# A change to a kernel

A Trainium2 kernel in raw Bass. Each change is traced through the code before it is run; then its result is given, and at the end why.

## The inputs

From the reference program:

~~~python
D_MODEL = 2048
BATCH = 1
SEQ = 1024
DEPTH = 2
CHUNK = 64
WINDOW = 128
WINDOW_CHUNKS = WINDOW // CHUNK
HEAD_DIM = 64
N_Q_HEADS = 16
N_KV_HEADS = 2
Q_PER_KV = N_Q_HEADS // N_KV_HEADS
D_ATTN = N_Q_HEADS * HEAD_DIM
D_KV = N_KV_HEADS * HEAD_DIM
D_RNN = 1024
N_RNN_BLOCKS = 16
RNN_BLOCK = D_RNN // N_RNN_BLOCKS
D_MIX = D_ATTN + D_RNN
D_IN = D_ATTN + 2 * D_KV + D_ATTN + D_RNN + D_RNN
CONV_WIDTH = 4
LRU_C = 8.0
ROPE_THETA = 10000.0
EPS = 1e-6
NEG_INF = -1e30
kernel_name = "hymba_swa_sink_rglru_hybrid"
_drawn_inputs = setup_inputs
def setup_inputs(seed: int = 0) -> dict:
    key = jax.random.key(seed)
    ks = jax.random.split(key, 16)
    f32 = jnp.float32
    x = jax.random.normal(ks[0], (BATCH, SEQ, D_MODEL), f32)
    norm_gain = 1.0 + 0.01 * jax.random.normal(ks[1], (DEPTH, D_MODEL), f32)
    w_in = jax.random.normal(ks[2], (DEPTH, D_MODEL, D_IN), f32) * D_MODEL ** -0.5
    conv_w = jax.random.normal(ks[3], (DEPTH, CONV_WIDTH, D_RNN), f32) * CONV_WIDTH ** -0.5
    conv_b = 0.01 * jax.random.normal(ks[4], (DEPTH, D_RNN), f32)
    w_rgate = jax.random.normal(ks[5], (DEPTH, N_RNN_BLOCKS, RNN_BLOCK, RNN_BLOCK), f32) * RNN_BLOCK ** -0.5
    b_rgate = 0.01 * jax.random.normal(ks[6], (DEPTH, D_RNN), f32)
    w_igate = jax.random.normal(ks[7], (DEPTH, N_RNN_BLOCKS, RNN_BLOCK, RNN_BLOCK), f32) * RNN_BLOCK ** -0.5
    b_igate = 0.01 * jax.random.normal(ks[8], (DEPTH, D_RNN), f32)
    a_c = jax.random.uniform(ks[9], (DEPTH, D_RNN), f32, minval=0.9, maxval=0.999)
    a0 = a_c ** (1.0 / LRU_C)
    lru_param = jnp.log(a0) - jnp.log1p(-a0)
    sinks = jax.random.normal(ks[10], (DEPTH, N_Q_HEADS), f32)
    w_out = jax.random.normal(ks[11], (DEPTH, D_MIX, D_MODEL), f32) * D_MIX ** -0.5
    final_gain = 1.0 + 0.01 * jax.random.normal(ks[12], (D_MODEL,), f32)
    return {"x": x, "norm_gain": norm_gain, "w_in": w_in, "conv_w": conv_w, "conv_b": conv_b,
            "w_rgate": w_rgate, "b_rgate": b_rgate, "w_igate": w_igate, "b_igate": b_igate,
            "lru_param": lru_param, "sinks": sinks, "w_out": w_out, "final_gain": final_gain}
def setup_inputs(seed=0):
    import zlib
    import numpy as np
    out = dict(_drawn_inputs(seed))
    spreads = {}
    factors = {'norm_gain': 8.0,
     'b_rgate': 8.0,
     'b_igate': 8.0,
     'sinks': 8.0,
     'final_gain': 33.621,
     'conv_b': 3.488}
    for name, (base, spread) in spreads.items():
        noise = np.random.default_rng([zlib.crc32(name.encode()), seed]).standard_normal(out[name].shape)
        drawn = base * np.exp(spread * noise) if base else spread * noise
        out[name] = __import__('jax').numpy.asarray(drawn.astype(out[name].dtype))
    for name, factor in factors.items():
        out[name] = (out[name] * factor).astype(out[name].dtype)
    return out
~~~

## The kernel

This version passes the check below. Parts that the changes do not touch are left out, as marked.

~~~python
from contextlib import ExitStack
import numpy as np
import concourse.bass as bass
from concourse import mybir
F32 = mybir.dt.float32
F32R = mybir.dt.float32r
ALU = mybir.AluOpType
ACT = mybir.ActivationFunctionType
AX_X = mybir.AxisListType.X
P = 128
DEPTH = 2
D = 2048
SEQ = 1024
TOK = 512
HALVES = SEQ // TOK
HD = 64
CH = 64
NCH = TOK // CH
KT = D // P
AT = 8
RT = 8
NKV = 2
TPK = AT // NKV
CW = 4
GW = 256
KU = 2
UPG = KT // KU
PG = 17
OG = 8
SLOTS = (PG + OG) * UPG
UNITS = DEPTH * SLOTS
TOTAL = HALVES * UNITS
RING = 4
AHEAD = RING - 1
STORES_A = ((0, 2), (4, 6), (8, 10), (12, 14))
STORES_S = ((2, 4), (6, 8), (10, 12), (14, 15), (15, 16))
STORES_W = ((0, 4), (4, 8), (8, 12), (12, 16))
NS = 14
LAST = HALVES - 1
SQ_AT = [0, 0, 1, 2, 2, 3, 4, 4, 5, 6, 6, 7, 8, 8, 9, 10]
XH_AT = [0, 0, 0, 0, 1, 1, 3, 3, 4, 5, 6, 7, 8, 8, 9, 10]
SETUP_AT = 20
GRING = 2
EPS = 1e-6
NEG = -1e30
O0 = PG * UPG
TILES = 2 * (PG + OG)
GROUPS = [("kv", 0), *(("q", g) for g in range(4)), ("xr", 0), ("gr", 0), ("xr", 1), ("ga", 0), ("xr", 2),
          ("ga", 1), ("xr", 3), ("ga", 2), ("ga", 3), ("gr", 1), ("gr", 2), ("gr", 3),
          *(("o", g) for g in range(OG))]
STREAM = [(g, j) for j in range(5) for g in range(2)] + [(g, j) for g in range(2) for j in range(5, UPG)]
STREAM += [(g, j) for g in range(2, PG + OG) for j in range(UPG)]
X_EARLY = 8
def tile_of(what, t):
    return 2 * GROUPS.index((what, t // 2)) + t % 2
def slot_of(what, t):
    return STREAM.index((GROUPS.index((what, t // 2)), UPG - 1)) + 1
SS = (11, 2)
KV_EV = 13
VT_TR = 18
Q_EV = 16
NB = NCH * NKV
S0 = [31 + 22 * b // 5 for b in range(NB)]
R0 = [slot_of("xr", j) + 6 * (j % 2) for j in range(RT)]
MS = 129
TAB_LD = 70
XQ = 166
XS = O0 + (OG - 1) * UPG + 1
GATES = [(what, 2 * g + m) for what, g in GROUPS if what in ("ga", "gr") for m in range(2)]
G0 = [slot_of(*gate) + 2 * (gate[1] % 2) for gate in GATES]
G1 = [max(G0[n] + 2, R0[t] + 10 if what == "gr" else 0) for n, (what, t) in enumerate(GATES)]
EV_K, EV_V = 0, 1
C_GAIN, C_SINK, C_CW, C_CB, C_BR, C_BI, C_LAM, NPAR = 0, 16, 24, 56, 64, 72, 80, 88
def build(nc, xt, w, gates, par, fgain, cossin, ident, out):
    with ExitStack() as ctx:
        def sb(name, shape, dt=F32):
            return ctx.enter_context(nc.sbuf_tensor(name, [P, *shape], dt))
        def sem(name):
            return ctx.enter_context(nc.semaphore(name))
# ... lines 80 to 82 left out
        q = sb("q", [AT, TOK])
        wraw = sb("wraw", [RING, KU * GW])
        wcut = sb("wcut", [RING, 2, KU * GW], F32R)
        kpad = sb("kpad", [2 * NKV, CH + TOK])
        vfeat = sb("vfeat", [CH + TOK])
        vtok = sb("vtok", [NCH, P])
        tab = sb("tab", [2, TOK])
        xcut = sb("xcut", [2, TOK], F32R)
        rstd = sb("rstd", [TOK])
        gy = sb("gy", [2, TOK])
        gt = sb("gt", [TOK])
        prob = sb("prob", [TPK, P])
        probT = sb("probT", [TPK, P])
# ... lines 96 to 102 left out
        khist = sb("khist", [DEPTH, CH])
# ... lines 104 to 110 left out
        mask = sb("mask", [CH])
        eps = sb("eps", [2])
        stat = sb("stat", [4, TPK])
        sp = sb("sp", [6, DEPTH, RT])
        decay4 = sb("decay4", [DEPTH, RT])
        r_in, i_in = sqr[:, 0, :], sqr[:, 1, :]
        rout = mu
        proj = [ctx.enter_context(nc.psum_tensor(f"proj{i}", [P, TOK], F32)) for i in range(4)]
        ps_s = ctx.enter_context(nc.psum_tensor("ps_s", [P, TPK, P], F32))
        ps_t = ctx.enter_context(nc.psum_tensor("ps_t", [P, TPK, P], F32))
        ps_v = ctx.enter_context(nc.psum_tensor("ps_v", [P, TPK, CH], F32))
        ps_g = ctx.enter_context(nc.psum_tensor("ps_g", [P, TOK], F32))
        ps_ss = ps_t[:, :, :].rearrange("p a b -> p (a b)")
        w_in = [sem(f"w_in{i}") for i in range(RING)]
# ... lines 125 to 147 left out
        cross_done = sem("cross_done")
        vtok_done = sem("vtok_done")
        gt_done = sem("gt_done")
        exp_done = sem("exp_done")
        pt_done = sem("pt_done")
        attn_done = sem("attn_done")
# ... lines 154 to 167 left out
        k_done = sem("k_done")
# ... lines 169 to 179 left out
        pool_set = sem("pool_set")
# ... lines 181 to 184 left out
        def at_unit(h, l, s):
            return h * UNITS + (l * SLOTS + s + 1)
        def at_evac(h, l, t):
            return h * (DEPTH * TILES) + (l * TILES + t + 5)
        def at_op(h, l, mix, k):
            return h * (DEPTH * 2 * KT) + (l * 2 * KT + mix * KT + k + 1)
        def at_acc(h, n):
            return h * (3 * KT - 2) - max(h - 1, 0) * X_EARLY + n - (X_EARLY if h else 0)
        def at_sq(h, n):
            return h * (3 * KT) - max(h - 1, 0) * X_EARLY + n - (X_EARLY if h else 0)
        def bank_of(l, tile):
            return proj[2 * ((l * (PG + OG) + tile // 2) % 2) + tile % 2]
        def per_layer(h, l, count, n):
            return h * (DEPTH * count) + (l * count + n)
        def x_sem(k):
            return x_in[KT // 2] if k == 1 else x_in[k // 2]
        @block.sync
        def _(sp_):
            def x_load(h, i):
                if i == 0:
                    for k in range(2):
                        sp_.dma_start(mixed[:, k, :], xt[h, :, k, :]).then_inc(x_sem(k), 16)
                else:
                    sp_.dma_start(mixed[:, 2 * i:2 * i + 2, :], xt[h, :, 2 * i:2 * i + 2, :]).then_inc(x_in[i], 16)
            sp_.dma_start(mixed[:, 0, :], xt[0, :, 0, :]).then_inc(x_sem(0), 16)
            sp_.dma_start(wraw[:, 0, :], w[0, 0]).then_inc(w_in[0], 16)
            sp_.dma_start(mixed[:, 1, :], xt[0, :, 1, :]).then_inc(x_sem(1), 16)
            sp_.dma_start(wraw[:, 1, :], w[0, 1]).then_inc(w_in[1], 16)
            x_load(0, 1)
            for u in (2, 3):
                sp_.dma_start(wraw[:, u, :], w[0, u]).then_inc(w_in[u], 16)
            for i in range(2, KT // 2):
                x_load(0, i)
            for h in range(HALVES):
                for l in range(DEPTH):
                    for s in range(SLOTS):
                        u = h * UNITS + l * SLOTS + s
                        if u + RING < TOTAL:
                            sp_.wait_ge(w_lo, u + 1)
                            ahead = (u + RING) % UNITS
                            sp_.dma_start(wraw[:, u % RING, :],
                                          w[ahead // SLOTS, ahead % SLOTS]).then_inc(w_in[u % RING], 16)
                        if l == 0 and s in (4, TAB_LD):
                            sp_.wait_ge(q_done, per_layer(h, s // TAB_LD, AT, 1))
                            sp_.dma_start(tab[:, 0, :], cossin[0, h]).then_inc(tab_in, 16)
                            sp_.dma_start(tab[:, 1, :], cossin[1, h]).then_inc(tab_in, 16)
                        if l == 0 and s == 60:
                            if h > 0:
                                sp_.wait_ge(out_done_s, 16 * len(STORES_W) * h)
                            sp_.dma_start(x[:, :, :], xt[h]).then_inc(xres_in, 16)
                        for a, b in STORES_W:
                            if h > 0 and l == 0 and s == NS + 2 * b:
                                sp_.wait_ge(scaled, (h - 1) * KT + b)
                                sp_.dma_start(out[h - 1, :, a:b, :], x[:, a:b, :]).then_inc(out_done_s, 16)
                        if s + 8 in R0:
                            j = R0.index(s + 8)
                            n = l * RT + j
                            sp_.wait_ge(gw_lo, h * (2 * DEPTH * RT) + (2 * n + 2))
                            sp_.dma_start(gw[:, n % GRING, :, :], gates[l, j]).then_inc(gw_in[n % GRING], 16)
                        if l == 1 and s == O0 + 12 and h < LAST:
                            sp_.wait_ge(op_lo, at_op(h, 1, 1, KT - 1))
                            for i in range(KT // 2):
                                x_load(h + 1, i)
            for a, b in STORES_S:
                sp_.wait_ge(scaled, LAST * KT + b)
                sp_.dma_start(out[LAST, :, a:b, :], x[:, a:b, :]).then_inc(out_done_s, 16)
            sp_.wait_ge(out_done_s, 16 * (LAST * len(STORES_W) + len(STORES_S)))
        @block.gpsimd
        def _(pool):
            pool.memset(gwcut[:, :, :, :].bitcast(F32), 0.0).then_inc(pool_set, 1)
            pool.memset(ones[:, :], 1.0).then_inc(pool_set, 1)
            pool.memset(khist[:, :, :], 0.0).then_inc(pool_set, 1)
            pool.memset(vhist[:, :, :], 0.0).then_inc(pool_set, 1)
            pool.memset(kpad[:, :, :], 0.0).then_inc(pool_set, 1)
            pool.wait_ge(pool_set, 5)
        @block.tensor
        def _(pe):
            pe.sem_inc(s_done, 1)
            pe.sem_inc(vt_done, 1)
            pe.sem_inc(g_done, 2 * GRING)
            def unit(h, l, s):
                u = l * SLOTS + s
                g, j = STREAM[s]
                if s == 0:
                    pe.wait_ge(evac, h * (DEPTH * TILES) + (l * TILES + 2))
                pe.wait_ge(w_lo, h * UNITS + (u + 1))
                for kk in range(KU):
# ... lines 272 to 274 left out
                    for m in range(2):
                        bank = proj[2 * ((l * (PG + OG) + g) % 2) + m]
                        c = kk * GW + m * P
                        for n, (a, b) in enumerate(((0, 0), (0, 1), (1, 0))):
                            if (kk, m, n) == (KU - 1, 1, 2) and s + 1 < SLOTS and STREAM[s + 1][1] == 0:
                                pe.wait_ge(evac, h * (DEPTH * TILES) + (l * TILES + 2 * STREAM[s + 1][0] + 2))
                            last = pe.matmul(bank[:, :], wcut[:, u % RING, a, c:c + P], operand[:, k, b, :],
                                             start=(k == 0 and n == 0), stop=(k == KT - 1 and n == 2))
                last.then_inc(unit_done, 1)
            def sum_of_squares(h, n):
                pe.wait_ge(acc_done, at_acc(h, KT * (n + 1)))
                if h == 0 and n == 0:
                    pe.wait_ge(par_in, 32)
                    pe.wait_ge(pool_set, 5)
                if n:
                    pe.wait_ge(pt_done, per_layer(h, n - 1, NB, NB))
                pe.matmul(ps_ss, ones[:, :], acc[:, :], start=True, stop=True).then_inc(ss_done, 1)
            def last_sum_of_squares(h):
                pe.wait_ge(acc_done, at_acc(h, KT * (DEPTH + 1) - 2))
                pe.wait_ge(pt_done, per_layer(h, DEPTH - 1, NB, NB))
                pe.matmul(ps_ss, ones[:, :], acc[:, :], start=True, stop=False)
                for k in (KT - 2, KT - 1):
                    pe.wait_ge(sq_done, at_sq(h, KT * DEPTH + k + 1))
                    last = pe.matmul(ps_ss, ones[:, :], sqr[:, k % 2, :], start=False, stop=k == KT - 1)
                last.then_inc(ss_done, 1)
            def v_transposes(h, l, i):
                if i == 0:
                    pe.wait_ge(k_done, per_layer(h, l, 5, 5))
                    pe.wait_ge(cross_done, per_layer(h, l, 2, 2))
                    pe.wait_ge(evac, at_evac(h, l, EV_V))
                else:
                    pe.wait_ge(vtok_done, per_layer(h, l, 2, i))
                for c in range(4):
                    t0 = CH * (4 * i + c)
                    last = pe.transpose(ps_t[:, c, :], vfeat[:, t0:t0 + P], idn[:, :])
                last.then_inc(vt_done, 1)
            def scores(h, l, b):
                kv, c = b // NCH, b % NCH
                if c == 0:
                    pe.wait_ge(q_done, per_layer(h, l, AT, TPK * (kv + 1)) + 1)
                if b > 0:
                    pe.wait_ge(exp_done, per_layer(h, l, (TPK + 1) * NB, (TPK + 1) * b))
                for t in range(TPK):
                    for odd in range(2):
                        last = pe.matmul(ps_s[HD * odd:HD * odd + HD, t, :],
                                         q[:, TPK * kv + t, CH * c:CH * c + CH],
                                         kpad[:, 2 * kv + odd, CH * c:CH * c + P], start=True, stop=True)
                last.then_inc(s_done, 1)
            def prob_transposes(h, l, b):
                pe.wait_ge(p_done, per_layer(h, l, NB, b + 1))
                if b > 0:
                    pe.wait_ge(pt_done, per_layer(h, l, NB, b))
                else:
                    pe.wait_ge(vtok_done, per_layer(h, l, 2, 2))
                for t in range(TPK):
                    last = pe.transpose(ps_t[:, t, :], prob[:, t, :], idn[:, :])
                last.then_inc(t_done, 1)
            def values(h, l, b):
                kv, c = b // NCH, b % NCH
                pe.wait_ge(pt_done, per_layer(h, l, NB, b + 1))
                if b > 0:
                    pe.wait_ge(attn_done, per_layer(h, l, NB, b))
                for odd in range(2):
                    last = pe.matmul(ps_v[HD * odd:HD * odd + HD, :, :], vtok[:, c, HD * kv:HD * kv + HD],
                                     probT[:, :, HD * odd:HD * odd + HD], start=True, stop=True)
                last.then_inc(v_done, 1)
            def gate(h, l, j, which):
                n = l * RT + j
                if which == 0:
                    pe.wait_ge(xc_lo, per_layer(h, l, RT, j + 1))
                    pe.wait_ge(gw_lo, h * (2 * DEPTH * RT) + (2 * n + 2 + 2 * GRING))
                    if j > 0:
                        pe.wait_ge(i_done, per_layer(h, l, RT, j))
                else:
                    pe.wait_ge(r_done, per_layer(h, l, RT, j + 1))
                for i, (a, b) in enumerate(((0, 0), (0, 1), (1, 0))):
                    last = pe.matmul(ps_g[:, :], gwcut[:, a, which, :], xcut[:, b, :],
                                     start=i == 0, stop=i == 2)
                last.then_inc(g_done, 1)
            for h in range(HALVES):
                for l in range(DEPTH):
                    for s in range(SLOTS):
# ... lines 357 to 361 left out
                        if s in (VT_TR, VT_TR + 2):
                            v_transposes(h, l, (s - VT_TR) // 2)
                        for b in range(NB):
                            if s == S0[b] + 4:
                                prob_transposes(h, l, b)
                            if s == S0[b] + 6:
                                values(h, l, b)
                        if s in S0:
                            scores(h, l, S0.index(s))
                        for j in range(RT):
                            if s in (R0[j] + 3, R0[j] + 4):
                                gate(h, l, j, s - R0[j] - 3)
            last_sum_of_squares(LAST)
        @block.scalar
        def _(act):
            def weight_hi(u):
                act.wait_ge(w_in[u % RING], 16 * (u // RING + 1))
                if u >= RING:
                    act.wait_ge(unit_done, u - RING + 1)
                act.activation(wcut[:, u % RING, 0, :], wraw[:, u % RING, :], ACT.Copy).then_inc(w_hi, 1)
            def x_hi(h, l, k):
                if l == 1:
# ... lines 384 to 391 left out
            def mixed_hi(h, l, k):
                n = GATES.index(("ga", k) if k < AT else ("gr", k - AT))
                act.wait_ge(mixed_done, per_layer(h, l, KT, n + 1))
                act.wait_ge(unit_done, at_unit(h, l, O0 - UPG + k // KU))
                act.activation(operand[:, k, 0, :], mixed[:, k, :], ACT.Copy).then_inc(op_hi, 1)
# ... lines 397 to 410 left out
            def gain(h, k):
                act.wait_ge(sq_done, at_sq(h, DEPTH * KT + k + 1))
                act.activation(x[:, k, :], x[:, k, :], ACT.Copy, scale=fg[:, k:k + 1]).then_inc(gained, 1)
            def early_square(h, k):
                act.wait_ge(x_sem(k), 16 * (h + 2))
                if k == 0:
                    act.wait_ge(mixed_done, per_layer(h, DEPTH - 1, KT, KT))
                if k > 2:
                    act.wait_ge(early_acc, h * (X_EARLY - 1) + (k - 2))
                to = gt[:, :] if k == 0 else gy[:, k % 2, :]
                act.activation(to, mixed[:, k, :], ACT.Square).then_inc(early_sq, 1)
            def root(h, n):
                act.wait_ge(ss_done, h * 3 + n + 1)
                if n == DEPTH:
                    act.wait_ge(scan_done, per_layer(h, 1, RT, RT))
                to = rout if n == DEPTH else rstd
                act.activation(to[:, :], ps_ss, ACT.Sqrt, scale=1.0 / D, bias=eps[:, 0:1]).then_inc(root_done, 1)
            def shift(h, l, n, tile):
                act.wait_ge(unit_done, at_unit(h, l, STREAM.index((tile // 2, UPG - 1))))
                if n == 1:
                    act.wait_ge(k_done, per_layer(h, l, 5, 4))
                if n > 1:
                    act.wait_ge(q_done, per_layer(h, l, AT, n - 1) + 1)
                for quad in range(4):
                    src, dst = 32 * quad, 32 * (quad ^ 1)
                    act.activation(gy[dst:dst + 32, 1, :], bank_of(l, tile)[src:src + 32, :],
                                   ACT.Copy).then_inc(shift_done, 1)
            def key_cross(h, l):
                act.wait_ge(k_done, per_layer(h, l, 5, 4))
                for kv in range(NKV):
                    a, b = HD * kv, HD * (1 - kv)
                    act.activation(kpad[b:b + HD, NKV * kv + 1 - kv, :],
                                   kpad[a:a + HD, NKV * kv + kv, :], ACT.Copy).then_inc(cross_done, 1)
            def v_copy(h, l, i):
                act.wait_ge(vt_done, per_layer(h, l, 2, i + 1) + 1)
                act.activation(vtok[:, 4 * i:4 * i + 4, :], ps_t[:, :, :], ACT.Copy, scale=0.5).then_inc(vtok_done, 1)
            def gate_tanh(h, l, n):
                act.wait_ge(evac, at_evac(h, l, tile_of(*GATES[n])))
                if n:
                    act.wait_ge(gate_done, per_layer(h, l, KT, n))
                act.activation(gt[:, :], gy[:, n % 2, :], ACT.Tanh, scale=0.5).then_inc(gt_done, 1)
            def exponent(h, l, b):
                act.wait_ge(max_done, per_layer(h, l, NB, b + 1))
                if b > 0:
                    act.wait_ge(t_done, per_layer(h, l, NB, b))
                act.activation(stat[:, 2, :], stat[:, 2, :], ACT.Exp, scale=HD ** -0.5).then_inc(exp_done, 1)
                for t in range(TPK):
                    act.activation(prob[:, t, :], ps_s[:, t, :], ACT.Exp, scale=HD ** -0.5,
                                   bias=stat[:, 1, t:t + 1], accum_out=stat[:, 3, t:t + 1]).then_inc(exp_done, 1)
            def prob_copy(h, l, b):
                act.wait_ge(t_done, per_layer(h, l, NB, b + 1))
                if b > 0:
                    act.wait_ge(v_done, per_layer(h, l, NB, b))
                act.activation(probT[:, :, :], ps_t[:, :, :], ACT.Copy).then_inc(pt_done, 1)
            def attn_out(h, l, b):
                kv, c = b // NCH, b % NCH
                act.wait_ge(v_done, per_layer(h, l, NB, b + 1))
                act.activation(mixed[:, TPK * kv:TPK * kv + TPK, CH * c:CH * c + CH], ps_v[:, :, :],
                               ACT.Copy).then_inc(attn_done, 1)
            def gate_weights_hi(h, l, j):
                n = l * RT + j
                act.wait_ge(gw_in[n % GRING], h * (16 * DEPTH * RT // GRING) + (16 * (n // GRING) + 16))
                act.wait_ge(g_done, h * (2 * DEPTH * RT) + (2 * n + 2 * GRING))
                for a in (0, HD):
                    act.activation(gwcut[a:a + HD, 0, :, a:a + HD], gw[a:a + HD, n % GRING, :, :],
                                   ACT.Copy).then_inc(gw_hi, 1)
            def conv_hi(h, l, j):
                act.wait_ge(conv_done, per_layer(h, l, RT, j + 1))
                act.wait_ge(g_done, per_layer(h, l, 2 * RT, 2 * j) + 2 * GRING)
                act.activation(xcut[:, 0, :], xc[:, :], ACT.Copy).then_inc(xc_hi, 1)
            def rnn_r(h, l, j):
                act.wait_ge(g_done, per_layer(h, l, 2 * RT, 2 * j + 1) + 2 * GRING)
                if j > 0:
                    act.wait_ge(m2_done, per_layer(h, l, RT, j))
                act.activation(r_in, ps_g[:, :], ACT.Tanh, scale=0.5,
                               bias=pars[:, l, C_BR + j:C_BR + j + 1]).then_inc(r_done, 1)
            def rnn_i(h, l, j):
                act.wait_ge(g_done, per_layer(h, l, 2 * RT, 2 * j + 2) + 2 * GRING)
                if j > 0:
                    act.wait_ge(scan_done, per_layer(h, l, RT, j))
                act.activation(i_in, ps_g[:, :], ACT.Tanh, scale=0.5,
                               bias=pars[:, l, C_BI + j:C_BI + j + 1]).then_inc(i_done, 1)
            def rnn_a(h, l, j):
                act.wait_ge(z_done, per_layer(h, l, RT, j + 1))
                if h > 0 and l == 0 and j == 0:
                    act.wait_ge(scaled, h * KT)
                act.activation(acc[:, :], r_in, ACT.Exp, scale=-1.0).then_inc(a_done, 1)
                act.activation(mu[:, :], r_in, ACT.Tanh).then_inc(a_done, 1)
                act.wait_ge(a_done, per_layer(h, l, 3 * RT, 3 * j + 2))
                act.activation(r_in, acc[:, :], ACT.Square).then_inc(a_done, 1)
            def rnn_mult(h, l, j):
                act.wait_ge(m2_done, per_layer(h, l, RT, j + 1))
                act.activation(mu[:, :], mu[:, :], ACT.Sqrt, scale=0.0625).then_inc(mult_done, 1)
# ... lines 504 to 517 left out
            act.activation(sp[:, 0, :, :], lam, ACT.Abs).then_inc(act_set, 1)
            act.wait_ge(act_set, 1)
            act.activation(sp[:, 1, :, :], sp[:, 0, :, :], ACT.Exp, scale=-1.0).then_inc(abs_done, 1)
            act.wait_ge(pool_set, 5)
            act.wait_ge(par_in, 32)
            for h in range(HALVES):
                for l in range(DEPTH):
                    for s in range(SLOTS):
# ... lines 526 to 566 left out
                        if s - 1 in G0:
                            gate_tanh(h, l, G0.index(s - 1))
                        for b in range(NB):
                            if s == S0[b] + 7:
                                attn_out(h, l, b)
                            if s == S0[b] + 5:
                                prob_copy(h, l, b)
                            if s == S0[b] + 2:
                                exponent(h, l, b)
                        for j in range(RT):
                            if s == R0[j] + 7:
# ... lines 578 to 609 left out
        def _(dve):
# ... lines 611 to 620 left out
            def mark(ins):
                ins.then_inc(step, 1)
                count[0] += 1
                dve.wait_ge(step, 1 + count[0])
            def weight_lo(u):
                dve.wait_ge(w_hi, u + 1)
                dve.tensor_tensor(wcut[:, u % RING, 1, :], wraw[:, u % RING, :],
                                  wcut[:, u % RING, 0, :].bitcast(F32), ALU.subtract).then_inc(w_lo, 1)
            def x_lo(h, l, k):
                dve.wait_ge(op_hi, at_op(h, l, 0, k))
                src, gain = (x if l == 1 else mixed), l % DEPTH
                dve.scalar_tensor_tensor(operand[:, k, 1, :], src[:, k, :], pars[:, gain, C_GAIN + k:C_GAIN + k + 1],
                                         operand[:, k, 0, :].bitcast(F32), ALU.mult, ALU.subtract).then_inc(op_lo, 1)
            def mixed_lo(h, l, k):
                dve.wait_ge(op_hi, at_op(h, l, 1, k))
                dve.tensor_tensor(operand[:, k, 1, :], mixed[:, k, :], operand[:, k, 0, :].bitcast(F32),
                                  ALU.subtract).then_inc(op_lo, 1)
# ... lines 638 to 652 left out
            def add_early_square(h, k):
                dve.wait_ge(early_sq, h * X_EARLY + (k + 1))
                if k > 1:
                    dve.wait_ge(early_acc, h * (X_EARLY - 1) + (k - 1))
                dve.tensor_tensor(gt[:, :], gt[:, :], gy[:, k % 2, :], ALU.add).then_inc(early_acc, 1)
            def reciprocal_root(h, n):
                dve.wait_ge(root_done, h * 3 + n + 1)
                if n == DEPTH:
                    dve.reciprocal(rout[:, :], rout[:, :]).then_inc(rout_done, 1)
                else:
                    dve.reciprocal(rstd[:, :], rstd[:, :]).then_inc(rstd_done, 1)
                    dve.wait_ge(rstd_done, h * DEPTH + n + 1)
            def scale_out(h, k):
                dve.wait_ge(rout_done, h + 1)
                dve.wait_ge(gained, h * KT + k + 1)
                dve.tensor_tensor(x[:, k, :], x[:, k, :], rout[:, :], ALU.mult).then_inc(scaled, 1)
            def tables(h, l):
                dve.wait_ge(tab_in, per_layer(h, l, 32, 32))
                dve.tensor_tensor(tab[:, 0, :], tab[:, 0, :], rstd[:, :], ALU.mult)
                mark(dve.tensor_tensor(tab[:, 1, :], tab[:, 1, :], rstd[:, :], ALU.mult))
            def rope(h, l, n, tile):
                dve.tensor_tensor(gy[:, 0, :], bank_of(l, tile)[:, :], tab[:, 0, :], ALU.mult)
                dve.wait_ge(shift_done, per_layer(h, l, 4 * (AT + 1), 4 * n + 4))
                dve.tensor_tensor(gy[:, 1, :], gy[:, 1, :], tab[:, 1, :], ALU.mult).then_inc(evac, 1)
                dve.wait_ge(evac, at_evac(h, l, tile))
            def group_done(h, l, tile):
                dve.wait_ge(unit_done, at_unit(h, l, STREAM.index((tile // 2, UPG - 1))))
            def keys(h, l):
                group_done(h, l, EV_K)
                rope(h, l, 0, EV_K)
                dve.wait_ge(s_done, per_layer(h, l, NB, 1))
                for kv in range(NKV):
                    a = HD * kv
                    dve.tensor_copy(kpad[a:a + HD, NKV * kv + kv, 0:CH], khist[a:a + HD, l, :]).then_inc(k_done, 1)
                    dve.tensor_tensor(kpad[a:a + HD, NKV * kv + kv, CH:CH + TOK], gy[a:a + HD, 0, :],
                                      gy[a:a + HD, 1, :], ALU.add).then_inc(k_done, 1)
            def vals(h, l):
                dve.wait_ge(vt_done, per_layer(h, l, 2, 1))
                dve.tensor_copy(vfeat[:, 0:CH], vhist[:, l, :]).then_inc(k_done, 1)
                dve.tensor_tensor(vfeat[:, CH:CH + TOK], bank_of(l, EV_V)[:, :], rstd[:, :],
                                  ALU.mult).then_inc(evac, 1)
            def keep_last_chunk(h, l):
                dve.wait_ge(k_done, per_layer(h, l, 5, 5))
                dve.wait_ge(cross_done, per_layer(h, l, 2, 2))
                dve.wait_ge(evac, at_evac(h, l, EV_V))
                for kv in range(NKV):
                    a = HD * kv
                    dve.tensor_copy(khist[a:a + HD, l, :], kpad[a:a + HD, NKV * kv + kv, TOK:TOK + CH])
                dve.tensor_copy(vhist[:, l, :], vfeat[:, TOK:TOK + CH])
            def query(h, l, t):
                group_done(h, l, tile_of("q", t))
                rope(h, l, t + 1, tile_of("q", t))
                dve.tensor_tensor(q[:, t, :], gy[:, 0, :], gy[:, 1, :], ALU.add).then_inc(q_done, 1)
            def gate_in(h, l, n):
                tile = tile_of(*GATES[n])
                group_done(h, l, tile)
                dve.tensor_tensor(gy[:, n % 2, :], bank_of(l, tile)[:, :], rstd[:, :], ALU.mult).then_inc(evac, 1)
            def silu(h, l, n):
                dve.wait_ge(gt_done, per_layer(h, l, KT, n + 1))
                dve.scalar_tensor_tensor(gy[:, n % 2, :], gt[:, :], 1.0, gy[:, n % 2, :],
                                         ALU.add, ALU.mult).then_inc(gate_done, 1)
            def gated(h, l, n):
                what, t = GATES[n]
                dve.wait_ge(gate_done, per_layer(h, l, KT, n + 1))
                if what == "ga":
                    dve.wait_ge(attn_done, per_layer(h, l, NB, NCH * (t // TPK + 1)))
                else:
                    dve.wait_ge(scan_done, per_layer(h, l, RT, t + 1))
                k = t if what == "ga" else AT + t
                dve.tensor_tensor(mixed[:, k, :], mixed[:, k, :], gy[:, n % 2, :], ALU.mult).then_inc(mixed_done, 1)
            def softmax_max(h, l, b):
                kv, c = b // NCH, b % NCH
                dve.wait_ge(s_done, per_layer(h, l, NB, b + 1) + 1)
                if c == 0 and h == 0:
                    mark(dve.tensor_tensor(ps_s[:, :, 0:CH], ps_s[:, :, 0:CH],
                                           mask[:, :].unsqueeze(1).to_broadcast([P, TPK, CH]), ALU.add))
                mark(dve.tensor_reduce(stat[:, 0, :], ps_s[:, :, :], AX_X, ALU.max))
                sink = pars[:, l, C_SINK + TPK * kv:C_SINK + TPK * kv + TPK]
                mark(dve.tensor_tensor(stat[:, 0, :], stat[:, 0, :], sink, ALU.max))
                mark(dve.tensor_tensor(stat[:, 2, :], sink, stat[:, 0, :], ALU.subtract))
                dve.tensor_scalar(stat[:, 1, :], stat[:, 0, :], -HD ** -0.5, None, ALU.mult).then_inc(max_done, 1)
            def softmax_norm(h, l, b):
                dve.wait_ge(exp_done, per_layer(h, l, (TPK + 1) * NB, (TPK + 1) * (b + 1)))
                mark(dve.tensor_tensor(stat[:, 3, :], stat[:, 3, :], stat[:, 2, :], ALU.add))
                mark(dve.reciprocal(stat[:, 3, :], stat[:, 3, :]))
                dve.tensor_tensor(prob[:, :, :], prob[:, :, :],
                                  stat[:, 3, :].unsqueeze(2).to_broadcast([P, TPK, P]),
                                  ALU.mult).then_inc(p_done, 1)
            def conv(h, l, j):
                group_done(h, l, tile_of("xr", j))
                dve.tensor_copy(xr[:, 0:CW - 1], chist[:, l, j, :])
                dve.tensor_tensor(xr[:, CW - 1:], bank_of(l, tile_of("xr", j))[:, :], rstd[:, :], ALU.mult).then_inc(evac, 1)
                dve.wait_ge(evac, at_evac(h, l, tile_of("xr", j)))
                dve.tensor_copy(chist[:, l, j, :], xr[:, TOK:TOK + CW - 1])
# ... lines 747 to 757 left out
            def gate_weights_lo(h, l, j):
                n = l * RT + j
                dve.wait_ge(gw_hi, h * (2 * DEPTH * RT) + (2 * n + 2))
                for a in (0, HD):
                    dve.tensor_tensor(gwcut[a:a + HD, 1, :, a:a + HD], gw[a:a + HD, n % GRING, :, :],
                                      gwcut[a:a + HD, 0, :, a:a + HD].bitcast(F32),
                                      ALU.subtract).then_inc(gw_lo, 1)
            def conv_lo(h, l, j):
                dve.wait_ge(xc_hi, per_layer(h, l, RT, j + 1))
                dve.tensor_tensor(xcut[:, 1, :], xc[:, :], xcut[:, 0, :].bitcast(F32),
                                  ALU.subtract).then_inc(xc_lo, 1)
            def lru_z(h, l, j):
                dve.wait_ge(r_done, per_layer(h, l, RT, j + 1))
                dve.tensor_scalar(r_in, r_in, 1.0, decay4[:, l, j:j + 1], ALU.add, ALU.mult).then_inc(z_done, 1)
            def lru_input(h, l, j):
                dve.wait_ge(i_done, per_layer(h, l, RT, j + 1))
                mark(dve.scalar_tensor_tensor(i_in, i_in, 1.0, xc[:, :], ALU.add, ALU.mult))
            def lru_m2(h, l, j):
                dve.wait_ge(a_done, per_layer(h, l, 3 * RT, 3 * j + 3))
                dve.scalar_tensor_tensor(mu[:, :], r_in, 1.0, mu[:, :], ALU.add, ALU.mult).then_inc(m2_done, 1)
            def lru_scan(h, l, j):
                dve.wait_ge(mult_done, per_layer(h, l, RT, j + 1))
                mark(dve.tensor_tensor(i_in, i_in, mu[:, :], ALU.mult))
                dve.tensor_tensor_scan(mixed[:, AT + j, :], acc[:, :], i_in, hlast[:, l, j:j + 1],
                                       ALU.mult, ALU.add).then_inc(scan_done, 1)
                dve.wait_ge(scan_done, per_layer(h, l, RT, j + 1))
                dve.tensor_copy(hlast[:, l, j:j + 1], mixed[:, AT + j, TOK - 1:TOK])
            def residual(h, l, t):
                if l == 0 and t == 0:
                    dve.wait_ge(xres_in, h * 16 + 16)
                group_done(h, l, tile_of("o", t))
                dve.tensor_tensor(x[:, t, :], bank_of(l, tile_of("o", t))[:, :], x[:, t, :], ALU.add).then_inc(evac, 1)
            def decay_table():
# ... lines 791 to 804 left out
                biases = pars[:, :, C_BR:C_BR + 2 * RT]
                dve.tensor_scalar(sinks, sinks, HD ** 0.5, None, ALU.mult).then_inc(dve_set, 1)
                dve.tensor_scalar(biases, biases, 0.5, None, ALU.mult).then_inc(dve_set, 1)
                dve.wait_ge(dve_set, 4)
# ... lines 809 to 812 left out
                x_lo(-1, DEPTH, k)
            for u in (2, 3):
                weight_lo(u)
            dve.wait_ge(pool_set, 5)
            for h in range(HALVES):
                for l in range(DEPTH):
                    for s in range(SLOTS):
# ... lines 820 to 845 left out
                            reciprocal_root(h, l)
                            tables(h, l)
                        if s == KV_EV + 1:
                            keys(h, l)
                        if s == KV_EV + 2:
                            vals(h, l)
                        if s == KV_EV + 3:
                            keep_last_chunk(h, l)
                        for t in range(AT):
                            if s == Q_EV + 4 * t + 1:
                                query(h, l, t)
                        for b in range(NB):
                            if s == S0[b] + 3:
                                softmax_norm(h, l, b)
                            if s == S0[b] + 1:
                                softmax_max(h, l, b)
                        if s in G0:
                            gate_in(h, l, G0.index(s))
# ... lines 864 to 904 left out
def rope_tables():
    inv = 10000.0 ** (-np.arange(0, HD, 2, dtype=np.float32) / np.float32(HD))
    ang = np.arange(SEQ, dtype=np.float32)[:, None] * inv.astype(np.float32)[None, :]
    d = np.arange(P) % HD
    cos = np.cos(ang)[:, d % 32].T
    sin = np.sin(ang)[:, d % 32].T * np.where(d < 32, -1.0, 1.0)[:, None]
    both = np.stack([cos, sin]).astype(np.float32)
    return np.ascontiguousarray(both.reshape(2, P, HALVES, TOK).transpose(0, 2, 1, 3))
def kernel(x, norm_gain, w_in, conv_w, conv_b, w_rgate, b_rgate, w_igate, b_igate,
# ... lines 914 to 916 left out
    def arr(a):
        return np.asarray(a)
    def tiles(a):
        a = arr(a)
        return np.moveaxis(a.reshape(*a.shape[:-1], -1, P), -1, 0)
# ... lines 922 to 926 left out
    w = np.concatenate([wi, wo], axis=1)[:, source, [j for _, j in STREAM]]
    w = w.reshape(DEPTH, SLOTS, P, KU * GW)
    gates = np.stack([arr(w_rgate), arr(w_igate)], axis=3).reshape(DEPTH, RT, P, 2, HD)
    sink = np.repeat(arr(sinks).reshape(DEPTH, AT, 2), HD, axis=2).transpose(2, 0, 1)
    cw = tiles(conv_w).transpose(0, 1, 3, 2).reshape(P, DEPTH, RT * CW)
    par = np.concatenate([tiles(norm_gain), sink, cw, tiles(conv_b), tiles(b_rgate), tiles(b_igate),
                          tiles(lru_param)], axis=2)
# ... lines 934 to 937 left out
    args = [nc.dram_tensor(f"in_{k}", a.shape, mybir.dt.from_np(a.dtype), kind="ExternalInput").ap()
            for k, a in arrays.items()]
    out = nc.dram_tensor("out_0", (HALVES, P, KT, TOK), F32, kind="ExternalOutput").ap()
# ... lines 941 to 945 left out
~~~

## The check

Each version is built for the chip and then run in the instruction-level simulator with its race detector on. The run must end, and the outputs must be finite and agree with the reference within bounds. A version can fail by a data race, a semaphore race, a deadlock, NaN or inf, wrong values, a read of memory that it has not written, or a refusal by the build. The simulator fills memory that was never written with NaN and refuses most reads of bytes that still belong to an earlier tile.

## Change 1, to the kernel above

~~~diff
--- before.py
+++ after.py
@@ -60,7 +60,7 @@
 VT_TR = 18
 Q_EV = 16
 NB = NCH * NKV
-S0 = [31 + 22 * b // 5 for b in range(NB)]
+VISIT = [31 + 22 * b // 5 for b in range(NB + 2)]
 R0 = [slot_of("xr", j) + 6 * (j % 2) for j in range(RT)]
 MS = 129
 TAB_LD = 70
@@ -68,7 +68,8 @@
 XS = O0 + (OG - 1) * UPG + 1
 GATES = [(what, 2 * g + m) for what, g in GROUPS if what in ("ga", "gr") for m in range(2)]
 G0 = [slot_of(*gate) + 2 * (gate[1] % 2) for gate in GATES]
-G1 = [max(G0[n] + 2, R0[t] + 10 if what == "gr" else 0) for n, (what, t) in enumerate(GATES)]
+G1 = [max(G0[n] + 2, R0[t] + 10 if what == "gr" else VISIT[NCH * (t // TPK + 1) + 1] + 2)
+      for n, (what, t) in enumerate(GATES)]
 EV_K, EV_V = 0, 1
 C_GAIN, C_SINK, C_CW, C_CB, C_BR, C_BI, C_LAM, NPAR = 0, 16, 24, 56, 64, 72, 80, 88
 def build(nc, xt, w, gates, par, fgain, cossin, ident, out):
@@ -83,7 +84,7 @@
         q = sb("q", [AT, TOK])
         wraw = sb("wraw", [RING, KU * GW])
         wcut = sb("wcut", [RING, 2, KU * GW], F32R)
-        kpad = sb("kpad", [2 * NKV, CH + TOK])
+        kboth = sb("kboth", [NKV, CH + TOK])
         vfeat = sb("vfeat", [CH + TOK])
         vtok = sb("vtok", [NCH, P])
         tab = sb("tab", [2, TOK])
@@ -116,9 +117,10 @@
         r_in, i_in = sqr[:, 0, :], sqr[:, 1, :]
         rout = mu
         proj = [ctx.enter_context(nc.psum_tensor(f"proj{i}", [P, TOK], F32)) for i in range(4)]
-        ps_s = ctx.enter_context(nc.psum_tensor("ps_s", [P, TPK, P], F32))
+        ps_sv = ctx.enter_context(nc.psum_tensor("ps_sv", [P, 2, TOK], F32))
+        ps_s = ps_sv[:, :, 0:2 * P].rearrange("p o (a b) -> p o a b", a=2)
+        ps_v = ps_sv[:, 0, 2 * P:].rearrange("p (a b) -> p a b", a=TPK)
         ps_t = ctx.enter_context(nc.psum_tensor("ps_t", [P, TPK, P], F32))
-        ps_v = ctx.enter_context(nc.psum_tensor("ps_v", [P, TPK, CH], F32))
         ps_g = ctx.enter_context(nc.psum_tensor("ps_g", [P, TOK], F32))
         ps_ss = ps_t[:, :, :].rearrange("p a b -> p (a b)")
         w_in = [sem(f"w_in{i}") for i in range(RING)]
@@ -185,7 +187,8 @@
         def at_unit(h, l, s):
             return h * UNITS + (l * SLOTS + s + 1)
         def at_evac(h, l, t):
-            return h * (DEPTH * TILES) + (l * TILES + t + 5)
+            order = {EV_V: 0, EV_K: 1}.get(t, t)
+            return h * (DEPTH * TILES) + (l * TILES + order + 5)
         def at_op(h, l, mix, k):
             return h * (DEPTH * 2 * KT) + (l * 2 * KT + mix * KT + k + 1)
         def at_acc(h, n):
@@ -255,8 +258,7 @@
             pool.memset(ones[:, :], 1.0).then_inc(pool_set, 1)
             pool.memset(khist[:, :, :], 0.0).then_inc(pool_set, 1)
             pool.memset(vhist[:, :, :], 0.0).then_inc(pool_set, 1)
-            pool.memset(kpad[:, :, :], 0.0).then_inc(pool_set, 1)
-            pool.wait_ge(pool_set, 5)
+            pool.wait_ge(pool_set, 4)
         @block.tensor
         def _(pe):
             pe.sem_inc(s_done, 1)
@@ -285,7 +287,7 @@
                 pe.wait_ge(acc_done, at_acc(h, KT * (n + 1)))
                 if h == 0 and n == 0:
                     pe.wait_ge(par_in, 32)
-                    pe.wait_ge(pool_set, 5)
+                    pe.wait_ge(pool_set, 4)
                 if n:
                     pe.wait_ge(pt_done, per_layer(h, n - 1, NB, NB))
                 pe.matmul(ps_ss, ones[:, :], acc[:, :], start=True, stop=True).then_inc(ss_done, 1)
@@ -314,11 +316,13 @@
                     pe.wait_ge(q_done, per_layer(h, l, AT, TPK * (kv + 1)) + 1)
                 if b > 0:
                     pe.wait_ge(exp_done, per_layer(h, l, (TPK + 1) * NB, (TPK + 1) * b))
-                for t in range(TPK):
+                for pair in range(2):
                     for odd in range(2):
-                        last = pe.matmul(ps_s[HD * odd:HD * odd + HD, t, :],
-                                         q[:, TPK * kv + t, CH * c:CH * c + CH],
-                                         kpad[:, 2 * kv + odd, CH * c:CH * c + P], start=True, stop=True)
+                        for m in range(2):
+                            rows = slice(HD * odd, HD * odd + HD)
+                            last = pe.matmul(ps_s[HD * m:HD * m + HD, odd, pair, :],
+                                             q[rows, TPK * kv + 2 * pair + m, CH * c:CH * c + CH],
+                                             kboth[rows, kv, CH * c:CH * c + P], start=True, stop=True)
                 last.then_inc(s_done, 1)
             def prob_transposes(h, l, b):
                 pe.wait_ge(p_done, per_layer(h, l, NB, b + 1))
@@ -336,7 +340,7 @@
                     pe.wait_ge(attn_done, per_layer(h, l, NB, b))
                 for odd in range(2):
                     last = pe.matmul(ps_v[HD * odd:HD * odd + HD, :, :], vtok[:, c, HD * kv:HD * kv + HD],
-                                     probT[:, :, HD * odd:HD * odd + HD], start=True, stop=True)
+                                     probT[:, 2 * odd:2 * odd + 2, :], start=True, stop=True)
                 last.then_inc(v_done, 1)
             def gate(h, l, j, which):
                 n = l * RT + j
@@ -362,12 +366,12 @@
                         if s in (VT_TR, VT_TR + 2):
                             v_transposes(h, l, (s - VT_TR) // 2)
                         for b in range(NB):
-                            if s == S0[b] + 4:
+                            if s == VISIT[b + 1] + 1:
                                 prob_transposes(h, l, b)
-                            if s == S0[b] + 6:
+                            if s == VISIT[b + 2]:
                                 values(h, l, b)
-                        if s in S0:
-                            scores(h, l, S0.index(s))
+                        if s in VISIT[:NB]:
+                            scores(h, l, VISIT.index(s))
                         for j in range(RT):
                             if s in (R0[j] + 3, R0[j] + 4):
                                 gate(h, l, j, s - R0[j] - 3)
@@ -428,7 +432,7 @@
             def shift(h, l, n, tile):
                 act.wait_ge(unit_done, at_unit(h, l, STREAM.index((tile // 2, UPG - 1))))
                 if n == 1:
-                    act.wait_ge(k_done, per_layer(h, l, 5, 4))
+                    act.wait_ge(k_done, per_layer(h, l, 5, 5))
                 if n > 1:
                     act.wait_ge(q_done, per_layer(h, l, AT, n - 1) + 1)
                 for quad in range(4):
@@ -436,11 +440,10 @@
                     act.activation(gy[dst:dst + 32, 1, :], bank_of(l, tile)[src:src + 32, :],
                                    ACT.Copy).then_inc(shift_done, 1)
             def key_cross(h, l):
-                act.wait_ge(k_done, per_layer(h, l, 5, 4))
+                act.wait_ge(k_done, per_layer(h, l, 5, 5))
                 for kv in range(NKV):
                     a, b = HD * kv, HD * (1 - kv)
-                    act.activation(kpad[b:b + HD, NKV * kv + 1 - kv, :],
-                                   kpad[a:a + HD, NKV * kv + kv, :], ACT.Copy).then_inc(cross_done, 1)
+                    act.activation(kboth[b:b + HD, kv, :], kboth[a:a + HD, kv, :], ACT.Copy).then_inc(cross_done, 1)
             def v_copy(h, l, i):
                 act.wait_ge(vt_done, per_layer(h, l, 2, i + 1) + 1)
                 act.activation(vtok[:, 4 * i:4 * i + 4, :], ps_t[:, :, :], ACT.Copy, scale=0.5).then_inc(vtok_done, 1)
@@ -455,7 +458,7 @@
                     act.wait_ge(t_done, per_layer(h, l, NB, b))
                 act.activation(stat[:, 2, :], stat[:, 2, :], ACT.Exp, scale=HD ** -0.5).then_inc(exp_done, 1)
                 for t in range(TPK):
-                    act.activation(prob[:, t, :], ps_s[:, t, :], ACT.Exp, scale=HD ** -0.5,
+                    act.activation(prob[:, t, :], ps_s[:, t // 2, t % 2, :], ACT.Exp, scale=HD ** -0.5,
                                    bias=stat[:, 1, t:t + 1], accum_out=stat[:, 3, t:t + 1]).then_inc(exp_done, 1)
             def prob_copy(h, l, b):
                 act.wait_ge(t_done, per_layer(h, l, NB, b + 1))
@@ -518,7 +521,7 @@
             act.activation(sp[:, 0, :, :], lam, ACT.Abs).then_inc(act_set, 1)
             act.wait_ge(act_set, 1)
             act.activation(sp[:, 1, :, :], sp[:, 0, :, :], ACT.Exp, scale=-1.0).then_inc(abs_done, 1)
-            act.wait_ge(pool_set, 5)
+            act.wait_ge(pool_set, 4)
             act.wait_ge(par_in, 32)
             for h in range(HALVES):
                 for l in range(DEPTH):
@@ -567,11 +570,11 @@
                         if s - 1 in G0:
                             gate_tanh(h, l, G0.index(s - 1))
                         for b in range(NB):
-                            if s == S0[b] + 7:
+                            if s == VISIT[b + 2] + 1:
                                 attn_out(h, l, b)
-                            if s == S0[b] + 5:
+                            if s == VISIT[b + 1] + 2:
                                 prob_copy(h, l, b)
-                            if s == S0[b] + 2:
+                            if s == VISIT[b] + 2:
                                 exponent(h, l, b)
                         for j in range(RT):
                             if s == R0[j] + 7:
@@ -683,8 +686,8 @@
                 dve.wait_ge(s_done, per_layer(h, l, NB, 1))
                 for kv in range(NKV):
                     a = HD * kv
-                    dve.tensor_copy(kpad[a:a + HD, NKV * kv + kv, 0:CH], khist[a:a + HD, l, :]).then_inc(k_done, 1)
-                    dve.tensor_tensor(kpad[a:a + HD, NKV * kv + kv, CH:CH + TOK], gy[a:a + HD, 0, :],
+                    dve.tensor_copy(kboth[a:a + HD, kv, 0:CH], khist[a:a + HD, l, :]).then_inc(k_done, 1)
+                    dve.tensor_tensor(kboth[a:a + HD, kv, CH:CH + TOK], gy[a:a + HD, 0, :],
                                       gy[a:a + HD, 1, :], ALU.add).then_inc(k_done, 1)
             def vals(h, l):
                 dve.wait_ge(vt_done, per_layer(h, l, 2, 1))
@@ -697,7 +700,7 @@
                 dve.wait_ge(evac, at_evac(h, l, EV_V))
                 for kv in range(NKV):
                     a = HD * kv
-                    dve.tensor_copy(khist[a:a + HD, l, :], kpad[a:a + HD, NKV * kv + kv, TOK:TOK + CH])
+                    dve.tensor_copy(khist[a:a + HD, l, :], kboth[a:a + HD, kv, TOK:TOK + CH])
                 dve.tensor_copy(vhist[:, l, :], vfeat[:, TOK:TOK + CH])
             def query(h, l, t):
                 group_done(h, l, tile_of("q", t))
@@ -724,9 +727,9 @@
                 kv, c = b // NCH, b % NCH
                 dve.wait_ge(s_done, per_layer(h, l, NB, b + 1) + 1)
                 if c == 0 and h == 0:
-                    mark(dve.tensor_tensor(ps_s[:, :, 0:CH], ps_s[:, :, 0:CH],
-                                           mask[:, :].unsqueeze(1).to_broadcast([P, TPK, CH]), ALU.add))
-                mark(dve.tensor_reduce(stat[:, 0, :], ps_s[:, :, :], AX_X, ALU.max))
+                    mark(dve.tensor_tensor(ps_s[:, :, :, 0:CH], ps_s[:, :, :, 0:CH],
+                                           mask[:, :].unsqueeze(1).unsqueeze(1).to_broadcast([P, 2, 2, CH]), ALU.add))
+                mark(dve.tensor_reduce(stat[:, 0, :].rearrange("p (o a) -> p o a", o=2), ps_s, AX_X, ALU.max))
                 sink = pars[:, l, C_SINK + TPK * kv:C_SINK + TPK * kv + TPK]
                 mark(dve.tensor_tensor(stat[:, 0, :], stat[:, 0, :], sink, ALU.max))
                 mark(dve.tensor_tensor(stat[:, 2, :], sink, stat[:, 0, :], ALU.subtract))
@@ -813,7 +816,7 @@
                 x_lo(-1, DEPTH, k)
             for u in (2, 3):
                 weight_lo(u)
-            dve.wait_ge(pool_set, 5)
+            dve.wait_ge(pool_set, 4)
             for h in range(HALVES):
                 for l in range(DEPTH):
                     for s in range(SLOTS):
@@ -846,18 +849,17 @@
                             reciprocal_root(h, l)
                             tables(h, l)
                         if s == KV_EV + 1:
+                            vals(h, l)
                             keys(h, l)
-                        if s == KV_EV + 2:
-                            vals(h, l)
                         if s == KV_EV + 3:
                             keep_last_chunk(h, l)
                         for t in range(AT):
                             if s == Q_EV + 4 * t + 1:
                                 query(h, l, t)
                         for b in range(NB):
-                            if s == S0[b] + 3:
+                            if s == VISIT[b] + 3:
                                 softmax_norm(h, l, b)
-                            if s == S0[b] + 1:
+                            if s == VISIT[b] + 1:
                                 softmax_max(h, l, b)
                         if s in G0:
                             gate_in(h, l, G0.index(s))
@@ -927,7 +929,8 @@
     w = np.concatenate([wi, wo], axis=1)[:, source, [j for _, j in STREAM]]
     w = w.reshape(DEPTH, SLOTS, P, KU * GW)
     gates = np.stack([arr(w_rgate), arr(w_igate)], axis=3).reshape(DEPTH, RT, P, 2, HD)
-    sink = np.repeat(arr(sinks).reshape(DEPTH, AT, 2), HD, axis=2).transpose(2, 0, 1)
+    sink = arr(sinks).reshape(DEPTH, NKV, 2, 2, 2).transpose(3, 0, 1, 4, 2).reshape(2, DEPTH, AT)
+    sink = np.repeat(sink, HD, axis=0)
     cw = tiles(conv_w).transpose(0, 1, 3, 2).reshape(P, DEPTH, RT * CW)
     par = np.concatenate([tiles(norm_gain), sink, cw, tiles(conv_b), tiles(b_rgate), tiles(b_igate),
                           tiles(lru_param)], axis=2)
~~~

### Trace

1. Hunks in order.
 - `VISIT` (18 entries) replaces `S0`.
 - `G1` gains a floor for "ga" gates.
 - `kpad[4, 576]` becomes `kboth[2, 576]`.
 - `ps_sv[P, 2, 512]` replaces `ps_s` and `ps_v`, which become views of it.
 - `at_evac` numbers V before K.
 - The Pool memset of `kpad` goes, and `pool_set` waits become 4.
 - `scores` contracts 64 rows instead of 128.
 - `values` takes `probT[:, 2 * odd:2 * odd + 2, :]`.
 - PE, ACT and DVE attention slots move.
 - `shift` (n == 1) and `key_cross` wait for `k_done` 5.
 - `exponent`, the mask add and the max use four-dimensional `ps_s`.
 - `vals` moves before `keys`, in slot 14.
 - The host's `sink` is reordered.

2. PSUM space. `proj` takes 4 banks, `ps_sv` 2 × 512 × 4 = 4096 bytes = 2 banks, `ps_t` 1 and `ps_g` 1: 8 in all, so it fits. `ps_s` is columns 0–255 of both `ps_sv` banks; `ps_v` is columns 256–511 of the first, call it bank A. Scores with odd = 0 and all values outputs therefore share bank A, where they used to have separate tensors.

3. Is the head layout consistent? For (pair, odd, m), `q[rows, TPK*kv+2*pair+m]` is head 8kv+4pair+2m+odd. It lands on partition half m, at score index 2·odd+pair. The sink reshapes to (kv, pair, m, odd) and transposes to (m, DEPTH, kv, odd, pair), so its column is 4kv+2·odd+pair on half m. Equal. After the transpose, `probT[:, 2*odd+pair, 64m+q]` feeds flat output 128·pair+64m+q = 64·(2pair+m)+q, which is tile 2pair+m on rows 64·odd, as `attn_out` copies it. Values agree.

4. Operand shapes. The values output is `[64, 4, 64]` and the moving operand `[128, 2, 128]`; both hold 256 elements per partition. Whether the builder compares dimensions or only counts is not shown; the arithmetic is right. The mask add has one PSUM input and one SBUF input. The max reads three free dimensions into a `[P, 2, 2]` view. Both are legal for VectorE.

5. Who writes `kboth` before scores? `keys` writes columns 0:64 from `khist` and 64:576 from `gy` on each kv's own half; `key_cross` copies all 576 to the other half after `k_done` 5. PE has waited on `cross_done` 2 in `v_transposes` at slot 18, before scores at 31. No byte is unwritten, and zero padding is no longer read. Next layer's overwrite waits for `s_done` of all 16 blocks.

6. `vals` lost the `group_done` that `keys` ran ahead of it. Can it read proj tile 1 too early? Group 0's last unit is STREAM index 12, so `unit_done` 13 is needed. The slots of `weight_lo` in the loop are left out; `AHEAD = 3` and the preloaded units 0–3 suggest unit s+3. If so, by slot 13 DVE has waited for `w_hi` of unit 16, and `weight_hi(16)` waits `unit_done` 16−4+1 = 13. That covers it transitively, on this inference about unseen lines.

7. Counts. In the first layer `vals` brings `evac` to 5 and `rope` to 6; the new `at_evac` gives V 5 and K 6. `k_done` is 1 from `vals` plus 4 from `keys` = 5. Four Pool memsets meet the waits of 4. All closed.

8. Slots. VISIT starts 31, 35, 39, 44, 48; VISIT[9] = 70, VISIT[16] = 101, VISIT[17] = 105. The last values is at 105 and the last `attn_out` at 106. G1 for ga t = 0 is max(74, 72) = 74; for t = 4 it is max(106, 107) = 107; for t = 5, 108. Order stays increasing, and DVE at 107 waits on ACT's 106. The `gy` slot of t = 4 is next filled at 112. No cycle appears here.

9. Attention buffers, middle trip b = 1. `exponent(2)` waits `t_done` for transposes of 1 before rewriting `prob`; `prob_copy(2)` waits `v_done` for values of 1 before rewriting `probT`; transposes of 2 wait for `pt_done` of 1. Byte-level reuse is ordered. Deadlock test: values(1) at slot 44 waits `prob_copy(1)` at ACT slot 41 and `attn_out(0)` at ACT slot 40, both earlier. It closes.

10. Does anything order the two tenants of bank A? PE at slot VISIT[b+2] runs `values(b)`, then `scores(b+2)`, in printed order. First pair, b = 0: `values(0)` waits only `pt_done` 1. On ACT, slot 37 runs `prob_copy(0)` and then `exponent(1)`, because the loop goes in b order. So `pt_done` 1 can be met while `exponent(1)` still reads `ps_s[:, 0, ...]` in bank A. The wait that proves those reads finished, `exp_done` 10, belongs to `scores(2)`, after values.

11. Could weight waits supply that order? Slot 39 needs unit 39's weights. With unit s+3, ACT prepares them in slot 36, before the slot 37 `exponent(1)`. `softmax_norm(1)`, which waits for the exponentials, is at DVE slot 38, preparing unit 41. This inferred schedule supplies no order.

12. The opposite direction. `scores(2)` follows `values(0)` on PE and writes bank A columns 0–255. `attn_out(0)` reads bank A columns 256–511 in ACT slot 40 once `v_done` is 1, the increment on the second values matmul. `scores(2)` has no `attn_done` wait; its waits are `exp_done` 10 and, at c == 0, `q_done`. With `exponent(1)` already over, PE starts eight score matmuls just as ACT is released to read the same bank. The pattern repeats for b = 0 to 13 in every layer and half.

13. Do disjoint columns help? The Trainium skill's PSUM page says any TensorE write against a ScalarE or VectorE access on one bank and 32-partition quadrant collides, even at disjoint columns, and that synchronisation must go by bank × quadrant. `attn_out` reads all 128 partitions and the scores write both halves, so quadrants overlap. `softmax_max(2)` on DVE also reads bank A beside `attn_out(0)`. `rope` and `shift` already both read one proj bank in the passing version, so PE writes are the new hazard.

14. Row tiles. Scores with odd = 0 and odd = 1 use different row halves, but write different banks, so the PE-against-PE rule is kept there.

15. Weighing. Layout, counts, slots and byte reuse agree. What remains is bank A: `scores(b+2)` against `attn_out(b)`, and `values(b)` against `exponent(b+1)`, unordered from the first block pair. The forecast is a PSUM bank conflict reported as a race. The doubts are that the bytes are disjoint, so a detector working by address alone would accept it, and the operand shapes of step 4.

Verdict before the run: it fails with a data race (chance of passing: 38 in 100).

### Result

The version failed with a data race.

~~~text
PsumBankConflict: PSUM bank conflict (core 0): PE WRITE(ps_sv) and the earlier Activation READ(ps_sv) both use PSUM bank 4, partitions 0-31, and nothing orders them: the earlier instruction is Activation instruction #122 and engine PE is only synchronized with Activation instructions through #119.
Prior Instruction I-14321 : ACT Activation out=[dt.float32@prob_set+128:[[512, 128], [1, 128]], dt.float32@stat_set+13:[[16, 128], [1, 1]]] in=[dt.float32@ps_sv_set+128:[[1024, 128], [1, 128]], dt.float32@stat_set+5:[[16, 128], [1, 1]], 0.125, 0] func=ActivationFunctionType.Exp  update:S[exp_done]++1
Current Instruction I-2360 :  PE Matmult wait:S[pt_done]>=1 out=[dt.float32@ps_sv_set+256:[[1024, 64], [1, 256]]] in=[dt.float32@probT_set:[[512, 128], [1, 256]], dt.float32@vtok_set:[[1024, 128], [1, 64]]] start_tensor_calc=True stop_tensor_calc=True tile_size=(128, 64) tile_position=(0, 0) 
~~~

## Trying a fix

Step 10 found it. The PE Matmult waiting `pt_done`>=1 is `values(0)`; the `Exp` read at `ps_sv_set+128` is `exponent(1)`, t = 1, in bank 4. Step 12's opposite pair needs mending too: `scores(b)` must wait for `attn_out(b-2)`. With all eight banks taken, waits suit.

~~~diff
--- before.py
+++ after.py
@@ -317,4 +317,6 @@
                 if b > 0:
                     pe.wait_ge(exp_done, per_layer(h, l, (TPK + 1) * NB, (TPK + 1) * b))
+                if b > 1:
+                    pe.wait_ge(attn_done, per_layer(h, l, NB, b - 1))
                 for pair in range(2):
                     for odd in range(2):
@@ -337,4 +339,5 @@
                 kv, c = b // NCH, b % NCH
                 pe.wait_ge(pt_done, per_layer(h, l, NB, b + 1))
+                pe.wait_ge(exp_done, per_layer(h, l, (TPK + 1) * NB, (TPK + 1) * min(b + 2, NB)))
                 if b > 0:
                     pe.wait_ge(attn_done, per_layer(h, l, NB, b))
~~~

Values now follow the next block's exponentials, which follow its DVE maximum; scores follow the copy from bank A. The `exp_done` count is the one `scores(b+2)` already awaited in that slot. The new `attn_done` wait makes PE slot `VISIT[b+2]` depend on ACT's next slot. With weights likely prepared at s+3, ACT there needs only the unit PE has already issued. A hidden ACT wait could still deadlock, and value errors were not yet exercised. Chance of passing: 83 in 100.

The patched version deadlocked.

~~~text
DeadlockException: Deadlock detected!
simulate(): machine quiescent with 43 timeline(s) still parked — deadlock:
  core 0 I-14617: parked on SemWait { wait: SyncWait { sync_type: semaphore, id: 126, ant_name: Some("g_done"), wait_mode: sem_ge_imm, wait_value: Some(7), wait_reg: None }, receive_overhead_ns: 4 }
  core 0 I-200: parked on SemWait { wait: SyncWait { sync_type: semaphore, id: 148, ant_name: Some("w_lo"), wait_mode: sem_ge_imm, wait_value: Some(63), wait_reg: None }, receive_overhead_ns: 0 }
  core 0 I-20417: parked on SemWait { wait: SyncWait { sync_type: semaphore, id: 123, ant_name: Some("s_done"), wait_mode: sem_ge_imm, wait_value: Some(8), wait_reg: None }, receive_overhead_ns: 7 }
  core 0 I-20419: parked on DeviceAcquire { device: Engine { engine: DVE, component: WAIT_STAGE }, role: OTHER, parts: DeviceParts { mask: 65535, mode: 0 } }
[cut]
~~~

### A second try, on top of the first

The first fault is gone: the run passes `values(0)`, but the first patch fell short by closing a cycle. `s_done`>=8 is DVE's `softmax_max(6)`, whose scores belong to PE slot `VISIT[6]` = 57. The new line makes `scores(6)` wait for `attn_out(4)`, at ACT slot 58. `g_done`>=7 fits `rnn_r(1)`: `R0[1]` = 54, and 3 + 4 = 7. It needs `gate(1, 0)`, issued at PE slot 57 after the scores. So ACT likely runs `rnn_r(1)` in left-out lines at slot 58 before `attn_out(4)`. `VISIT[12]` = 83 = `R0[5]` + 3 repeats the slip. The message is cut. A repair can take `attn_out` ahead of that wait: one slot earlier, at `VISIT[b + 2]`, where its own `values` already stands before the gates on PE.

~~~diff
--- before.py
+++ after.py
@@ -574,5 +574,5 @@
                             gate_tanh(h, l, G0.index(s - 1))
                         for b in range(NB):
-                            if s == VISIT[b + 2] + 1:
+                            if s == VISIT[b + 2]:
                                 attn_out(h, l, b)
                             if s == VISIT[b + 1] + 2:
~~~

At ACT slot 57, and likewise 83, `attn_out` needs only `values`, whose waits lead to exponentials and probability copies from earlier ACT slots. Then the scores, the gate and `rnn_r` follow in turn. No `R0[j] + 4` meets a `VISIT` slot, so the second gate adds no such cycle. Counts and bank order stay as patched. The risk is another left-out wait on ACT before `attn_out`, or wrong values that the deadlock hid. Chance of passing: 84 in 100.

The patched version passed the check.

The run confirms that the bank conflict is gone and that `attn_out` one slot earlier breaks the cycle; it was not run on a chip. The patch cures the fault but gives up two overlaps: `values(b)` with `exponent(b+1)`, and `scores(b+2)` with `attn_out(b)`. The place of `rnn_r` was a guess at left-out lines. In the second try, "`VISIT[12]` = 83 = `R0[5]` + 3" is false: `R0[4]` is 80, `R0[5]` is 86. Issuing the gates before the scores on PE is another place to mend; no run tested it.

## Why change 1 failed

The deciding rule is that accesses by two engines collide by bank × 32-partition quadrant, even at disjoint columns. It comes from the Trainium skill's PSUM page, and the message agrees. Before the change `ps_v` had its own tensor and bank, so `values` needed no wait for the exponentials and `scores` none for `attn_out`.

The second fault was a cycle of waits. Each engine takes its queue in order, so a new wait on PE also holds back the gate issued behind it. ACT must be able to reach the awaited `attn_out` without needing that gate. Before the first try, `scores` had no `attn_done` wait, so PE went on to its gate while ACT stood ahead of `attn_out`.

On the chip the run of the failing version would go wrong if the accesses overlap: status 1004 and wrong reads.

The trace in hindsight. Step 10 decided it. Step 1 is false for DVE's softmax slots: `VISIT[b]` equals the old `S0[b]` and the offsets +1 and +3 stay, so they do not move. Step 13 is too narrow in "so PE writes are the new hazard": in the first half the mask add of `softmax_max(8)` is a DVE write to bank A, and no wait shown orders it against `attn_out(6)`. The PSUM page counts reads against reads too, so `softmax_max(2)` beside `attn_out(0)` is a further hazard on the chip. Neither pair was run to a report; in the patched version the `attn_done` wait in `scores` orders both.

The result settles step 15's doubts: the checker goes by bank and partitions, not by bytes, and the build accepted the operands of `values`. Steps 6 and 11 rested on an inferred `weight_lo` schedule. Step 12's second pair, `scores(2)` against `attn_out(0)`, was not run to a report either; the patched version orders it.

To carry over. When PSUM tensors are packed into one bank, list every pair of accesses that two different engines make to one bank and 32-partition quadrant, and find what orders each pair, even where the columns are disjoint. Then follow each added wait through the engines' in-order queues, for it also holds back everything issued behind it.
